# A change to a kernel

A Trainium2 kernel in Tile for eight cores. Each change is traced through the code before it is run; then its result is given, and at the end why.

## The inputs

From the reference program:

~~~python
D_MODEL = 1024
BATCH = 1
SEQ = 512
DEPTH = 2
DA_HEADS = 4
DA_QK_DIM = 64
DA_V_DIM = 2 * DA_QK_DIM
DA_WIDTH = DA_HEADS * DA_V_DIM
Q_BLOCK = 128
HG_HEADS = 4
HG_K = 128
HG_V = 128
HG_KW = HG_HEADS * HG_K
HG_WIDTH = HG_HEADS * HG_V
HG_CHUNK = 64
SG_GROUPS = 8
SG_CHUNK = 128
SG_WIDTH = D_MODEL
SG_GROUP_DIM = SG_WIDTH // SG_GROUPS
REL_BUCKETS = 32
REL_MAX_DIST = 128
D_FF = -(-8 * D_MODEL // (3 * 256)) * 256
N_EVEN = (DEPTH + 1) // 2
N_ODD = DEPTH // 2
EVEN_SPLITS = (DA_WIDTH, DA_WIDTH, DA_WIDTH, HG_KW, HG_KW, HG_KW, HG_WIDTH, HG_WIDTH)
EVEN_IN = sum(EVEN_SPLITS)
ODD_IN = 2 * SG_WIDTH
EPS = 1e-6
kernel_name = 'hybrid_diffattn_hgrn2_sgu_encoder'
_drawn_inputs = setup_float32
def setup_float32(seed: int = 0) -> dict:
    key = jax.random.key(0)
    ks = jax.random.split(key, 22)
    def nrm(k, shape, scale):
        return jax.random.normal(k, shape, jnp.float32) * scale
    return {
        'x': nrm(ks[0], (BATCH, SEQ, D_MODEL), 1.0),
        'rel_bias': nrm(ks[1], (REL_BUCKETS, DA_HEADS), 0.5),
        'norm_mix': 1.0 + nrm(ks[2], (DEPTH, D_MODEL), 0.02),
        'norm_ffn': 1.0 + nrm(ks[3], (DEPTH, D_MODEL), 0.02),
        'norm_final': 1.0 + nrm(ks[4], (D_MODEL,), 0.02),
        'w_in_even': nrm(ks[5], (N_EVEN, D_MODEL, EVEN_IN), D_MODEL ** -0.5),
        'w_out_even': nrm(ks[6], (N_EVEN, DA_WIDTH + HG_WIDTH, D_MODEL), (DA_WIDTH + HG_WIDTH) ** -0.5),
        'lambda_q1': nrm(ks[7], (N_EVEN, DA_QK_DIM), 0.1),
        'lambda_k1': nrm(ks[8], (N_EVEN, DA_QK_DIM), 0.1),
        'lambda_q2': nrm(ks[9], (N_EVEN, DA_QK_DIM), 0.1),
        'lambda_k2': nrm(ks[10], (N_EVEN, DA_QK_DIM), 0.1),
        'da_subln': 1.0 + nrm(ks[11], (N_EVEN, DA_V_DIM), 0.02),
        'hg_lb_fwd': nrm(ks[12], (N_EVEN, HG_KW), 0.1),
        'hg_lb_bwd': nrm(ks[13], (N_EVEN, HG_KW), 0.1),
        'hg_norm': 1.0 + nrm(ks[14], (N_EVEN, HG_V), 0.02),
        'w_in_odd': nrm(ks[15], (N_ODD, D_MODEL, ODD_IN), D_MODEL ** -0.5),
        'sg_norm': 1.0 + nrm(ks[16], (N_ODD, SG_WIDTH), 0.02),
        'sg_w': nrm(ks[17], (N_ODD, SG_GROUPS, SG_CHUNK, SG_CHUNK), SG_CHUNK ** -0.5),
        'sg_b': 1.0 + nrm(ks[18], (N_ODD, SG_GROUPS, SG_CHUNK), 0.1),
        'w_out_odd': nrm(ks[19], (N_ODD, SG_WIDTH, D_MODEL), SG_WIDTH ** -0.5),
        'w_ffn_in': nrm(ks[20], (DEPTH, D_MODEL, 2 * D_FF), D_MODEL ** -0.5),
        'w_ffn_out': nrm(ks[21], (DEPTH, D_FF, D_MODEL), D_FF ** -0.5),
    }
def setup_float32(seed=0):
    import zlib
    import numpy as np
    out = dict(_drawn_inputs(seed))
    spreads = {}
    factors = {'norm_ffn': 3.325,
     'norm_final': 23.544,
     'lambda_q2': 6.661,
     'lambda_k2': 8.0,
     'da_subln': 4.415,
     'hg_norm': 6.483,
     'sg_norm': 106.75,
     'lambda_q1': 64.0,
     'lambda_k1': 64.0,
     'sg_b': 21.487}
    for name, (base, spread) in spreads.items():
        noise = np.random.default_rng([zlib.crc32(name.encode()), seed]).standard_normal(out[name].shape)
        drawn = base * np.exp(spread * noise) if base else spread * noise
        out[name] = __import__('jax').numpy.asarray(drawn.astype(out[name].dtype))
    for name, factor in factors.items():
        out[name] = (out[name] * factor).astype(out[name].dtype)
    return out
def setup_inputs():
    return {k: jnp.asarray(v).astype(jnp.bfloat16) for k, v in setup_float32(0).items()}
~~~

## The kernel

This version passes the check below. Parts that the changes do not touch are left out, as marked.

~~~python
import contextlib
import numpy as np
import ml_dtypes
import concourse.bass as bass
from concourse import mybir
ALL = ("core_a", "core_b", "hbm")
BF = mybir.dt.bfloat16
F32 = mybir.dt.float32
ACT = mybir.ActivationFunctionType
OP = mybir.AluOpType
AX = mybir.AxisListType
G = [list(range(8))]
# ... lines 13 to 22 left out
def _bucket(rel):
# ... lines 24 to 27 left out
    for i, t in enumerate((12, 16, 23, 32, 46, 64, 91)):
        if n < t:
            return base + 8 + i
    return base + 15
def _scan_matrices():
    M = np.zeros((128, NL), np.float32)
    for li, B in enumerate(LEVELS):
        for t in range(128):
            mid = (t // (2 * B)) * 2 * B + B
            if t >= mid:
                M[mid:t + 1, li * 128 + t] = 1
            else:
                M[t + 1:mid, li * 128 + t] = 1
    for t in range(128):
        M[:t + 1, 7 * 128 + t] = 1
        M[t + 1:, 8 * 128 + t] = 1
    return M
def _block_masks():
    m = np.zeros((128, 5, 32), np.float32)
    for li, B in enumerate((8, 4, 2, 1)):
        for j in range(128):
            for i in range(32):
                jj = j % 32
                if jj // (2 * B) == i // (2 * B) and (jj // B) % 2 == 0 and (i // B) % 2 == 1:
                    m[j, li, i] = 1
    for j in range(128):
# ... lines 54 to 59 stand in the diff
    Mr = M.copy()
    for b in range(9):
        Mr[:, b * 128:(b + 1) * 128] = M[::-1, b * 128:(b + 1) * 128][:, ::-1]
    K = _block_masks()
    Kr = K[::-1, :, ::-1]
    cb = np.zeros((8, 128, CW), np.float32)
    for c in range(8):
        cb[c, :, 0:NL] = M if c % 2 == 0 else Mr
        cb[c, :, NL:NL + 160] = (K if c % 2 == 0 else Kr).reshape(128, 160)
    cs = np.zeros((128, SW), np.float32)
    cs[:, 0:128] = np.eye(128)
    cs[:, 128:256] = np.eye(128)[::-1]
    for b in range(4):
        for p in range(16):
            cs[16 * b + p, 256 + 16 * (3 - b) + p] = 1
            cs[64 + 16 * b + p, 256 + 16 * (3 - b) + p] = 1
    cf = np.zeros((8, 128, 132), np.float32)
    for c in range(8):
        for i in range(128):
            cf[c, i, i % 64] = 1
        cf[c, :, 64:128] = cf[c, :, 0:64]
        cf[c, :, 128] = 1 - c % 2
# ... lines 82 to 92 left out
def kernel(tc, ins, outs):
    nc = tc.nc
    PE, DVE, AC, POOL, SP = nc.tensor, nc.vector, nc.scalar, nc.gpsimd, nc.sync
    out = outs[0][0]
    cb_d, cs_d, cf_d, oh_d = (nc.inline_tensor(a, name=n) for a, n in zip(_constants(), ("k_cb", "k_cs", "k_cf", "k_oh")))
    pid = SP.partition_id()
    par = pid % 2
    head = pid // 2
    x = ins["x"][0]
    with contextlib.ExitStack() as st:
        sb = st.enter_context(tc.sbuf_pool(name="sb", bufs=1))
# ... lines 104 to 112 left out
        tc.keep_in_program_order(AC.preload_act_table_set("natural_log_exp_and_others"))
        cs = sb.tile([128, SW], BF, name="cs")
        AC.dma_start(out=cs[:], in_=cs_d[:, :])
        nrow0 = sb.tile([8, 128], BF, name="nrow0")
        POOL.dma_start(out=nrow0[:], in_=ins["norm_mix"][0].rearrange("(k p) -> k p", p=128))
        nrow = sb.tile([35, 128], BF, name="nrow")
        POOL.dma_start(out=nrow[0:16, :], in_=ins["norm_mix"][:, :].rearrange("l (k p) -> (l k) p", p=128))
        oh = sb.tile([32, 1280], BF, name="oh")
        rb = sb.tile([32, 1], BF, name="rb")
        POOL.dma_start(out=rb[:], in_=ins["rel_bias"][:, :])
        POOL.dma_start(out=nrow[16:32, :], in_=ins["norm_ffn"][:, :].rearrange("l (k p) -> (l k) p", p=128))
        POOL.dma_start(out=nrow[32:33, :], in_=ins["hg_norm"][:, :])
        POOL.dma_start(out=nrow[33:34, :], in_=ins["da_subln"][:, :])
        POOL.dma_start(out=nrow[34:35, :], in_=ins["sg_norm"][:, :])
        lamt = sb.tile([128, 4, 64], BF, name="lamt")
        for i, n in enumerate(("lambda_q1", "lambda_k1", "lambda_q2", "lambda_k2")):
            POOL.dma_start(out=lamt[:, i, :], in_=ins[n][0].partition_broadcast(128))
        xt = []
        xr = x.rearrange("(b p) d -> b p d", p=128)
        for a in range(4):
            t = [par * 3, par + 1, 2 - par, 3 - par * 3][a]
            xa = bg.tile([128, 1024], BF, name=f"x{a}", tag="ev")
            SP.dma_start(out=xa[:], in_=xr[bass.ds(t, 1)].squeeze(0))
            xt.append(xa[:])
        W = ins["w_in_even"][0].rearrange("(k p) n -> p k n", p=128)
        win = sb.tile([128, 8, 896], BF, name="win", tag="win")
        wtok, wch = win[:, :, 0:384], win[:, :, 384:896]
        def load_w(dst, off):
            SP.dma_start(out=dst, in_=W[:, :, bass.ds(off, 128)])
        cb = sb.tile([128, CW], BF, name="cb")
        cf = sb.tile([128, 132], F32, name="cf")
        load_w(wtok[:, :, 0:128], 2048 + par * 512 + head * 128)
        load_w(wch[:, :, 0:128], 1536 + head * 128)
        SP.dma_start(out=cb[:], in_=cb_d[bass.ds(pid, 1)].squeeze(0))
        load_w(wtok[:, :, 128:256], 3072 + head * 128)
        SP.dma_start(out=oh[:], in_=oh_d[:, bass.ds(par * 1280, 1280)])
        SP.dma_start(out=cf[:], in_=cf_d[bass.ds(pid, 1)].squeeze(0))
        load_w(wch[:, :, 128:256], 512 + head * 128)
        load_w(wch[:, :, 256:384], 0 + head * 128)
# ... lines 152 to 177 stand in the diff
        P64, P64b = cs[0:64, 256:320], cs[64:128, 256:320]
        fold, foldp = cf[:, 0:64], cf[:, 0:128]
        m0, m1 = cf[:, 128:129], cf[:, 129:130]
        nlow = sb.tile([2, 1], F32, name="nlow")
        DVE.tensor_scalar(nlow[:], I[0:2, 1:2], -1.0, None, OP.mult)
        halves = sb.tile([128, 3, 3, 128], BF, name="halves")
        half_k, half_q = halves[:, 0], halves[:, 1]
        for l, B in enumerate((64, 32, 16)):
            for z in range(2):
                POOL.memset(halves[:, 2, l].rearrange("p (n z b) -> p n z b", z=2, b=B)[:, :, z], 1.0 - z)
        for i in range(2):
            POOL.tensor_scalar(halves[:, i], halves[:, 2], cf[:, 130 + i:131 + i], cf[:, 129 - i:130 - i], OP.mult, OP.add)
        onesf = sb.tile([64, 128], F32, name="onesf")
        POOL.memset(onesf[:], 1.0)
        nhalf = sb.tile([128, 64], F32, name="nhalf")
        DVE.memset(nhalf[:], -0.5)
        neg1 = sb.tile([128, 1], F32, name="neg1")
        DVE.memset(neg1[:], -1.0)
        ones128 = sb.tile([128, 128], BF, name="ones128")
        DVE.memset(ones128[:], 1.0)
        onesb = ones128[:, 0:1]
        one1 = sb.tile([1, 128], BF, name="one1")
        DVE.memset(one1[:], 1.0)
        def warm(n, r=1):
            w = bank("warm")
            rhs = ones128[:].unsqueeze(1).broadcast_to([128, r, 128])
            for i in range(n):
                tc.keep_in_program_order(PE.matmul(w[:, 0:128 * r].rearrange("p (r t) -> p r t", r=r), lhsT=ones128[:], rhs=rhs, start=True, stop=True))
        def rstd_of(ms, name, eps=True):
            w = ms.shape[-1]
            r = sb.tile([ms.shape[0], w], F32, name=name)
            if eps:
                POOL.tensor_scalar(r[:], ms, EPS, None, OP.add)
                ms = r[:]
            POOL.tensor_tensor(r[:], ms, nhalf[0:ms.shape[0], 0:w], OP.pow)
# ... lines 213 to 215 left out
        def rstd_act(ms, out_, tmp):
            AC.activation(tmp, ms, ACT.Ln, bias=epst[0:ms.shape[0]])
            AC.activation(out_, tmp, ACT.Exp, scale=-0.5)
        def sig(dst, src, n, name, tag=None):
            e = wk.tile([128, n], BF, name=name + "e", tag="sge")
            AC.activation(e[:], src, ACT.Exp, scale=-1.0)
# ... lines 222 to 224 left out
            AC.activation(dst, l[:], ACT.Exp, scale=-1.0)
# ... lines 226 to 228 left out
        PE.transpose(pt[:, 0:8], nrow0[:], I[0:8, 0:8])
# ... lines 230 to 232 left out
        for a in range(4):
# ... lines 234 to 243 left out
            for h in range(2):
                tp = bank("tp")
                for k in range(4):
                    PE.matmul(tp[:, k * 128:(k + 1) * 128], lhsT=xt[a][:, h * 512 + k * 128:h * 512 + (k + 1) * 128], rhs=dr[:], start=True, stop=True)
# ... lines 248 to 256 left out
        payA = sb.tile([128, 8, 4, 16], BF, name="payA")
        payB = sb.tile([128, 8, 4, 16], BF, name="payB")
        pz = bank("pz")
        for a in range(4):
            z = pz[:, a * 128:(a + 1) * 128]
            for k in range(8):
                PE.matmul(z, lhsT=hnT[:, k, a * 128:(a + 1) * 128], rhs=wtok[:, k, 0:128], start=k == 0, stop=k == 7)
        def chan(lo, n, name):
            p = bank(name)
            for k in range(8):
                PE.matmul(p[:, 0:n], lhsT=wch[:, k, lo:lo + 128], rhs=hnT[:, k, 0:n], start=k == 0, stop=k == 7)
            return p
        def tok(lo, tiles, name):
            p = bank(name)
            for a in range(tiles):
                for k in range(8):
                    PE.matmul(p[:, a * 128:(a + 1) * 128], lhsT=hnT[:, k, a * 128:(a + 1) * 128], rhs=wtok[:, k, lo:lo + 128], start=k == 0, stop=k == 7)
# ... lines 274 to 284 left out
        PE.transpose(pt[:, 0:35], nrow[:], I[0:35, 0:35])
        DVE.tensor_copy(gT[:], pt[:, 0:35])
        gmix1, gffn = gT[:, 8:16], [gT[:, 16:24], gT[:, 24:32]]
        hgc = gT[:, 32:33]
        subc = sb.tile([128, 1], F32, name="subc")
        DVE.tensor_scalar(subc[:], gT[:, 33:34], 0.8, None, OP.mult)
        bd = nc.dram_tensor("bd_scr", [1408], BF)
        brow = sb.tile([1, 1408], BF, name="brow", tag="wfo2")
        POOL.memset(brow[:, 1280:1408], 0.0)
        for lo, hi in ((0, 512), (512, 1024), (1024, 1280)):
            pb = bank("pb")
            PE.matmul(pb[0:1, 0:hi - lo], lhsT=rb[:], rhs=oh[:, lo:hi], start=True, stop=True)
            DVE.tensor_copy(brow[:, lo:hi], pb[0:1, 0:hi - lo])
        SP.dma_start(out=bd[:], in_=brow[0])
        hank = sb.tile([128, 5, 128], BF, name="hank")
        bap = bd[:]
        hank_src = bass.AP(bap.tensor, bap.offset, [[1, 128], [256, 5], [1, 128]])
        SP.dma_start(out=hank[:], in_=hank_src)
        xown = sb.tile([128, 512], BF, name="xown")
        xo = x.rearrange("(b r p) (h f) -> r h b p f", b=4, p=16, h=2)
        for h in range(2):
            SP.dma_start(out=xown[64 * h:64 * h + 64, :], in_=xo[bass.ds(pid, 1)].squeeze(0)[h])
# ... lines 307 to 316 stand in the diff
        dq = sb.tile([128, 256], BF, name="dq")
        E = sb.tile([128, 9, 4, 128], BF, name="E", tag="wfo1")
        def decays(c):
            for a in range(4):
                pd = bank2("pd")
                PE.matmul(pd[:, 0:384], lhsT=lT[:, a, :], rhs=MT[:, c * 384:(c + 1) * 384], start=True, stop=True)
                AC.activation(E[:, 3 * c:3 * c + 3, a, :], pd[:, 0:384].rearrange("p (l i) -> p l i", l=3), ACT.Exp, scale=-1.0)
        lz = wk.tile([128, 512], F32, name="lz", tag="sgl")
        AC.activation(lz[:], ez[:], ACT.Ln, bias=1.0)
        fz = wk.tile([128, 512], BF, name="fz", tag="sge")
        AC.activation(fz[:], lz[:], ACT.Exp, scale=-1.0)
        decays(0)
        DVE.tensor_tensor(kk[:].rearrange("p a i -> p (a i)"), ez[:], fz[:], OP.mult)
        kT = sb.tile([128, 512], BF, name="kT", tag="s2")
        tk = bank("tk", BF)
        for a in range(4):
            PE.transpose(tk[:, a * 128:(a + 1) * 128], kk[:, a, :], I)
        DVE.tensor_copy(kT[:], tk[:, 0:512])
        decays(1)
        sq = wk.tile([128, 512], BF, name="sq", tag="act")
        sig(sq[:], pq[:], 512, "sq")
        DVE.tensor_tensor(qT[:], sq[:], pq[:], OP.mult)
# ... lines 339 to 350 left out
        smaj = lambda ap: ap.rearrange("p (b R t) -> p b R t", b=2, R=8)
        km = sb.tile([128, 3, 512], BF, name="km")
        qm = sb.tile([128, 3, 512], BF, name="qm")
        for m_, t_, h_ in ((km, kT, half_k), (qm, qT, half_q)):
            for l in (2, 0, 1):
                (POOL if l == 2 else DVE).tensor_tensor(m_[:, l].rearrange("p (a i) -> p a i", a=4), r4(t_), h_[:, l, :].unsqueeze(1).broadcast_to([128, 4, 128]), OP.mult)
# ... lines 357 to 365 left out
        POOL.tensor_tensor(Kx[:, 7], Ef[:, 8], kT[:], OP.mult)
        DVE.tensor_tensor(Qx[:, 6], Ef[:, 6], qT[:], OP.mult)
        POOL.tensor_tensor(Qx[:, 7], Ef[:, 7], qT[:], OP.mult)
# ... lines 369 to 374 left out
        POOL.tensor_scalar(QX[:, 0, :], xq(7, 2), T32[:, 1:2], None, OP.mult)
        POOL.tensor_scalar(QX[:, 2, :], xq(7, 3), T32[:, 2:3], None, OP.mult)
        POOL.tensor_scalar(QX[:, 1, :], QX[:, 2, :], T32[:, 1:2], None, OP.mult)
        le = sb.tile([128, 2, 64], F32, name="le")
        POOL.tensor_tensor(le[:, 0], lamt[:, 0], lamt[:, 1], OP.mult)
        POOL.tensor_tensor(le[:, 1], lamt[:, 2], lamt[:, 3], OP.mult)
# ... lines 381 to 388 left out
        for qa in range(2):
            es, rs = [], []
            ess.append((es, rs))
# ... lines 392 to 394 left out
            for s in range(2):
                pss = bank("pss")
                P = slice(64 * s, 64 * s + 64)
                PE.matmul(pss[:], lhsT=dq[P, qa * 128:(qa + 1) * 128], rhs=dk[P, :], start=True, stop=False)
                PE.matmul(pss[:], lhsT=J, rhs=hank[:, 1 - qa:5 - qa, :], start=False, stop=True)
# ... lines 400 to 406 left out
                es.append(e)
                rs.append(r)
# ... lines 409 to 413 left out
            dgs.append(dg)
        pat = bank2("pat")
        for a in range(4):
            PE.matmul(pat[:, a * 128:(a + 1) * 128], lhsT=xk(0, a), rhs=xq(0, a), start=a == 0, stop=False, skip_group_check=True)
        for l, B in ((1, 64), (2, 32)):
            for a in range(4):
                for q in range(128 // B):
                    s2 = slice(B * q, B * q + B)
                    c2 = slice(a * 128 + B * q, a * 128 + B * q + B)
                    PE.matmul(pat[s2, c2], lhsT=Kx[:, l, c2], rhs=Qx[:, l, c2], start=False, stop=False, skip_group_check=True)
# ... lines 424 to 427 left out
        for l0, l1 in ((4, 5), (0, 4)):
# ... lines 429 to 431 left out
            for lv in range(l0, l1):
                for a in range(4):
                    for q in range(4):
                        s1 = slice(a * 128 + 32 * q, a * 128 + 32 * q + 32)
                        s2 = slice(32 * q, 32 * q + 32)
                        L, R = (kT[:, s1], qT[:, s1]) if lv == 4 else (Kx[:, 3 + lv, s1], Qx[:, 3 + lv, s1])
                        PE.matmul(vm[s2, lv - l0, a, :], lhsT=L, rhs=R, start=True, stop=True)
            DVE.tensor_tensor(msk[:, l0:l1], vm, masks[:, l0:l1, :].unsqueeze(2).broadcast_to([128, n, 4, 32]), OP.mult)
        for half in range(2):
            pc = bank("pc")
            for i in range(3):
                pr = PAIRS[half * 3 + i]
                PE.matmul(pc[:, i * 128:(i + 1) * 128], lhsT=xk(7, pr[0]), rhs=rhsq[pr], start=True, stop=True)
            AC.activation(attc[:, half * 3:half * 3 + 3, :], pc[:, 0:384].rearrange("p (c i) -> p c i", i=128), ACT.Copy)
        pTs = []
        for qa in range(2):
            es, dg = ess[qa][0], dgs[qa]
            tp = bank("tpp")
            for k in range(4):
                for s_ in range(2):
                    PE.matmul(tp[:, k * 128:(k + 1) * 128], lhsT=es[s_][:, k * 128:(k + 1) * 128], rhs=dg[:, s_], start=s_ == 0, stop=s_ == 1)
            pT = wk.tile([128, 4, 128], BF, name="pT", tag="pT")
            pTs.append(pT)
            for h in range(2):
                H = slice(2 * h, 2 * h + 2)
                src = tp[:].rearrange("p (k q) -> p k q", k=4)[:, H]
                if h == 0:
                    DVE.tensor_copy(pT[:, H], src)
                else:
                    AC.activation(pT[:, H], src, ACT.Copy)
        DVE.tensor_tensor(payA[:, :, 2:4, :].rearrange("p R b t -> p b R t"), smaj(pgs[:]), smaj(sg[:]), OP.mult)
        pa4 = pat[:].rearrange("p (a i) -> p a i", a=4)
        for l in (4, 0, 1, 2, 3):
            for q in range(4):
                s2 = slice(32 * q, 32 * q + 32)
                PE.matmul(pa4[s2, :, s2], lhsT=I[:, s2], rhs=msk[:, l], start=False, stop=l == 3, skip_group_check=True)
# ... lines 468 to 470 left out
        for b in range(4):
            o_ = po[:, b * 128:(b + 1) * 128]
            for a in range(b):
                PE.matmul(o_, lhsT=itok[:, a, :], rhs=attc[:, PAIRS.index((a, b)), :], start=a == 0, stop=False)
            PE.matmul(o_, lhsT=itok[:, b, :], rhs=attT[:, b, :], start=b == 0, stop=True)
        DVE.tensor_copy(payB[:, :, 0:2, :].rearrange("p R b t -> p b R t"), smaj(po[:, 0:256]))
        AC.activation(payB[:, :, 2:4, :].rearrange("p R b t -> p b R t"), smaj(po[:, 256:512]), ACT.Copy)
        for qa in range(2):
            pv = bank2("pv")
            for k in range(4):
                PE.matmul(pv[:, 0:128], lhsT=vtok[:, k, :], rhs=pTs[qa][:, k, :], start=k == 0, stop=k == 3)
            DVE.tensor_copy(payA[:, :, qa, :], pv[:, 0:128].rearrange("p (R t) -> p R t", R=8))
        for p, _ in reversed(pools):
# ... lines 484 to 488 left out
        fl = lambda t: t[:].rearrange("p R b t -> p R (b t)")
        with tc.collective(replica_groups=G, shared_outs=[gA[:], gB[:]], sems=2) as cc:
            ra, rb_ = cc.sems
            i1 = cc.remote_dma_broadcast_einops(fl(gB), fl(payB), remote_sem=rb_, rearrange="R p S f -> S p R f")
            i2 = cc.remote_dma_broadcast_einops(fl(gA), fl(payA), remote_sem=ra, rearrange="R p S f -> S p R f")
            cc.wait_inc(rb_, i1, acquire=[gB[:]])
            cc.wait_inc(ra, i2, acquire=[gA[:]])
        oT = sb.tile([128, 8, 64], BF, name="oT")
        b4 = lambda ap: ap.rearrange("p h (b t) -> p h b t", b=4)
        def rev(ap):
# ... lines 499 to 501 left out
            return bass.AP(ap.tensor, ap.offset + st_ * (n - 1), d)
# ... lines 503 to 512 left out
        for u in range(2):
            tc.keep_in_program_order(AC.activation(b4(sqo[:, 0:256].rearrange("p (h t) -> p h t", h=4))[:, :, 2 * u:2 * u + 2, :], src_a[u], ACT.Square))
# ... lines 515 to 522 left out
        for u, src, gc in both:
            U = slice(256 * u, 256 * u + 256)
            PE.matmul(pso[u][:, 0:256], lhsT=ones128[:], rhs=sqo[:, U], start=True, stop=True)
            tc.keep_in_program_order(AC.activation(rso[:, U], pso[u][:, 0:256], ACT.Ln, scale=1.0 / 128, bias=epst[:]))
        for u, src, gc in both:
            U = slice(256 * u, 256 * u + 256)
            tc.keep_in_program_order(AC.activation(rsb[:, U], rso[:, U], ACT.Exp, scale=-0.5))
            DVE.scalar_tensor_tensor(oT[:, 4 * u:4 * u + 4, :].rearrange("p h t -> p (h t)"), src[:].rearrange("p h t -> p (h t)"), gc, rsb[:, U], OP.mult, OP.mult)
        def proj_begin(res):
            ps_ = [bank("op0"), bank("op1")]
            for u in range(2):
                for i, r in enumerate(res):
                    PE.matmul(ps_[u][:, 0:256], lhsT=I, rhs=r[:, 256 * u:256 * u + 256], start=i == 0, stop=False, skip_group_check=True)
            return ps_
        def proj_steps(p, steps, last, after0=None, between=None):
            n = len(steps)
            def one(i, u):
                l, w = steps[i]
                for h in range(2):
                    PE.matmul(p[u][64 * h:64 * h + 64, 0:256], lhsT=l, rhs=w[:, 512 * h + 256 * u:512 * h + 256 * u + 256], start=False, stop=last and i == n - 1, skip_group_check=True)
            if last:
                for u in range(2):
                    for i in range(n):
                        one(i, u)
                        if u == 1 and between is not None and i in (n // 2 - 1, n // 2 + 1):
                            between(int(i > n // 2))
                    if u == 0 and after0 is not None:
                        after0()
            else:
                for i in range(n):
                    for u in range(2):
                        one(i, u)
        def square_sum(p, name):
            junk = wk.tile([128, 512], BF, name=name + "j", tag="junk")
            s = sb.tile([128, 2], F32, name=name + "s")
            for u in range(2):
                AC.activation(junk[:, 256 * u:256 * u + 256], p[u][:, 0:256], ACT.Square, scale=1.0 / 32, accum_out=s[:, u:u + 1])
            pp = bank("rpp")
            for u in range(2):
                tc.keep_in_program_order(PE.matmul(pp[:, 0:1], lhsT=foldp, rhs=s[:, u:u + 1], start=u == 0, stop=u == 1))
            return pp[:, 0:1]
        class Spread:
            def __init__(self, p, name, g):
                self.p, self.name, self.gv = p, name, g.rearrange("p (h j) -> p j h", h=2)
                self.hi = wk.tile([128, 512], BF, name=name + "hi", tag="hi")
                self.mine = wk.tile([128, 4, 128], BF, name=name + "m", tag="mine")
            def evac(self, u):
                for j in (2 * u, 2 * u + 1):
                    c0 = 128 * (j % 2)
                    tc.keep_in_program_order(DVE.tensor_copy(self.hi[:, 128 * j:128 * j + 128], self.p[u][:, c0:c0 + 128]))
            def turn(self, j):
# ... lines 574 to 593 stand in the diff
                name = self.name
                pp = square_sum(self.p, name)
# ... lines 596 to 602 stand in the diff
                pp = bank("npp")
                tc.keep_in_program_order(PE.matmul(pp[0:2, 0:64], lhsT=onesf[:, 0:2], rhs=sd[:], start=True, stop=True))
                h = sb.tile([2, 64], BF, name=name + "rh")
                DVE.tensor_copy(h[:], pp[0:2, 0:64])
# ... lines 607 to 623 stand in the diff
                pp = bank("npp")
                tc.keep_in_program_order(PE.matmul(pp[:, 0:64], lhsT=onesf[0:64], rhs=sd[:], start=True, stop=True))
# ... lines 626 to 635 stand in the diff
            proj_steps(p, steps, True, after0=lambda: sp.evac(0), between=sp.turn)
# ... lines 637 to 685 stand in the diff
                    for gu in range(2):
                        for h in range(2):
                            mm(tiles(banks[2 * c + gu][:]), lhsT=W[:, j + 4 * h, 352 * gu + 128 * c:352 * gu + 128 * c + 128], rhs=piece(ev, j, h), start=j == 0 and h == 0, stop=j == 3 and h == 1)
# ... lines 689 to 695 stand in the diff
                for z in range(2):
                    for g in range(2):
                        b0 = 64 * z + 32 * g
                        mm(tiles(banks[5][b0:b0 + 32, 0:256]), lhsT=W[:, j + 4 * h, 352 * g + 320:352 * g + 352], rhs=piece(ev, j, h)[:, 4 * z:4 * z + 4], start=i == 0, stop=i == 7)
            for i, (j, h) in enumerate(JH):
                for g in range(2):
                    mm(tiles(banks[4][64 * g:64 * g + 64, :]), lhsT=W[:, j + 4 * h, 352 * g + 256:352 * g + 320], rhs=piece(ev, j, h), start=i == 0, stop=i == 7)
            raf = ra[:].rearrange("p R t -> p (R t)")
            p = None
            for c in range(3):
                m = 96 if c == 2 else 128
                pg, pu = banks[2 * c], banks[2 * c + 1]
                t = wk.tile([128, 512], F32, name="ft", tag="ft")
                tu = wk.tile([128, 512], BF, name="tu", tag="tu")
                def scaled(dst, src, r_):
                    tc.keep_in_program_order(DVE.tensor_tensor(dst, src, r_, OP.mult))
                if c == 2:
                    for z in range(2):
                        Z = slice(256 * z, 256 * z + 256)
                        for q, dst in enumerate((t, tu)):
                            b0 = 64 * z + 32 * q
                            scaled(dst[64:96, Z], pu[b0:b0 + 32, 0:256], raf[b0:b0 + 32, Z])
                n = 64 if c == 2 else 128
                scaled(t[0:n, :], pg[0:n, :], raf[0:n, :])
                sl = wk.tile([128, 512], BF, name="sl", tag="sl")
                AC.activation(sl[0:m, :], t[0:m, :], ACT.Silu)
                src = (pg, slice(64, 128)) if c == 2 else (pu, slice(0, 128))
                scaled(tu[0:n, :], src[0][src[1], :], raf[src[1], :])
# ... lines 724 to 737 stand in the diff
                    return proj_spread(p, steps, *nxt)
                else:
                    proj_steps(p, steps, True)
            return p
        sgw = sb.tile([128, 128], BF, name="sgw")
        POOL.dma_start(out=sgw[:], in_=ins["sg_w"][0, 0])
        sgb = sb.tile([1, 128], BF, name="sgb")
        POOL.dma_start(out=sgb[:], in_=ins["sg_b"][0])
        gfin = sb.tile([128, 512], BF, name="gfin")
        for h in range(2):
            POOL.dma_start(out=gfin[64 * h:64 * h + 64, :], in_=ins["norm_final"][512 * h:512 * h + 512].partition_broadcast(64))
        swT = sb.tile([128, 128], BF, name="swT")
# ... lines 750 to 770 stand in the diff
        ur_ = wk.tile([128, 512], F32, name="ur_", tag="ft")
        tc.keep_in_program_order(DVE.tensor_tensor(N4(vr_[:]), N4(pvv[:]), nat(ra[:]), OP.mult))
        AC.activation(vT[:], vr_[:], ACT.Gelu)
        tc.keep_in_program_order(AC.preload_act_table_set("natural_log_exp_and_others"))
        vq = wk.tile([128, 512], BF, name="vq", tag="hn")
        tc.keep_in_program_order(DVE.tensor_tensor(vq[:], vT[:], vT[:], OP.mult))
        vts = wk.tile([128, 512], BF, name="vts", tag="xc")
        tc.keep_in_program_order(DVE.tensor_scalar(vts[:], vT[:], gT[:, 34:35], None, OP.mult))
        pss_ = bank("pvs")
        for b in range(4):
            PE.matmul(pss_[:, b:b + 1], lhsT=vq[:, b * 128:(b + 1) * 128], rhs=onesb, start=True, stop=True)
        vss = sb.tile([128, 4], F32, name="vss")
        tc.keep_in_program_order(DVE.tensor_copy(vss[:], pss_[:, 0:4]))
        pvt = bank("pvt", BF)
        for b in range(4):
            PE.transpose(pvt[:, b * 128:(b + 1) * 128], vts[:, b * 128:(b + 1) * 128], I)
        warm(7, 4)
        vg = sb.tile([128, 4, 128], BF, name="vg", tag="s2")
# ... lines 789 to 800 stand in the diff
        AC.activation(vs1[:], vs1[:], ACT.Ln, scale=1.0 / 1024, bias=epst[:])
        tc.keep_in_program_order(AC.activation(vr[:], vs1[:], ACT.Exp, scale=-0.5))
        tc.keep_in_program_order(AC.activation(uT[:], ur_[:], ACT.Gelu))
        pgt = bank("pgate")
        PE.matmul(pgt[:].rearrange("c (b p) -> c b p", b=4), lhsT=one1[:, 0:128], rhs=sgb[:].unsqueeze(1).broadcast_to([1, 4, 128]), start=True, stop=False, skip_group_check=True)
        for b in range(4):
            vn = wk.tile([128, 128], BF, name="vn", tag="vn")
            DVE.tensor_scalar(vn[:], vg[:, b, :], vr[:, b:b + 1], None, OP.mult)
            PE.matmul(pgt[:, b * 128:(b + 1) * 128], lhsT=vn[:], rhs=swT[:], start=False, stop=b == 3, skip_group_check=True)
        warm(6, 4)
# ... lines 811 to 823 stand in the diff
        pgf = wk.tile([128, 512], F32, name="pgf", tag="ft")
        for u in range(2):
            U = slice(256 * u, 256 * u + 256)
            DVE.tensor_tensor(pgf[:, U], p[u][:, 0:256], gfin[:, U], OP.mult)
        r = sb.tile([128, 2], F32, name="fr")
        rstd_act(pp, r[:, 0:1], r[:, 1:2])
        hn = wk.tile([128, 512], BF, name="hnf", tag="hi")
        fin = sb.tile([128, 8, 512], BF, name="fin", tag="hn")
        ov = out.rearrange("(b R p) (h f) -> h b p R f", b=4, R=8, h=2)
        with tc.collective(replica_groups=G, shared_outs=[fin[0:64], fin[64:128]], sems=2) as cc:
            incs = []
            for h in range(2):
                H = slice(64 * h, 64 * h + 64)
                if h == 0:
                    DVE.tensor_scalar(hn[H], pgf[H], r[H, 0:1], None, OP.mult)
                else:
                    AC.activation(hn[H], pgf[H], ACT.Copy, scale=r[H, 0:1])
                incs.append(cc.remote_dma_broadcast_einops(fin[H], hn[H], remote_sem=cc.sems[h], repeat="R p f -> S p R f"))
            for h in range(2):
                cc.wait_inc(cc.sems[h], incs[h], acquire=[fin[64 * h:64 * h + 64]])
        for h in range(2):
            for b in range(4):
                r0 = 64 * h + 16 * b
                (SP, AC)[b % 2].dma_start(out=ov[h, b], in_=fin[r0:r0 + 16])
~~~

## The check

Each version is built for the chip and then run in the instruction-level simulator with its race detector on. The run must end, and the outputs must be finite and agree with the reference within bounds. A version can fail by a data race, a semaphore race, a deadlock, NaN or inf, wrong values, a read of memory that it has not written, or a refusal by the build. The simulator fills memory that was never written with NaN and refuses most reads of bytes that still belong to an earlier tile. Tile gives a tile its slot at its first write; tiles of one tag take their slots in the order in which the code first writes them, while other ready work may be reordered; a deadlock over slots is found when the kernel is built. The race detector takes semaphore waits and drains, with what follows from them, as order. Queue order serves between TensorE's matmuls and transposes, except in the row-tile case below; on another engine it does not order a compute instruction's write after an earlier compute instruction's read, whatever the distance. It also counts as data races, when nothing orders them, two engines on one PSUM bank and 32-partition quadrant, reads included; two matmuls from different row tiles of one tiling mode into one bank and quadrant; and two Pool instructions in which different Q7 cores both read or both write the same 16 partitions, the cores being counted from each operand's start partition. A wait on an engine's compute instruction covers its earlier compute instructions. Most reads of SBUF or PSUM bytes last written under another tensor's name are refused, padding included.

## Change 1, to the kernel above

~~~diff
--- before.py
+++ after.py
@@ -54,6 +54,7 @@
         m[j, 4, j % 32] = 1
     return m
 CW = NL + 160
+PRE = 7
 SW = 128 + 128 + 64
 def _constants():
     M = _scan_matrices()
@@ -152,26 +153,41 @@
         load_w(wtok[:, :, 256:384], 1024 + head * 128)
         load_w(wch[:, :, 384:512], 3584 + head * 128)
         wfi = [None, None]
-        def load_wfi(l, gate=None, part=(0, 2)):
-            if wfi[l] is None:
-                wfi[l] = sb.tile([128, 8, 704], BF, name=f"wfi{l}", tag=("wfi", "win")[l])
-            w = wfi[l]
+        wts, queue, after_entry = {}, [], []
+        def weight(name, shape, tag):
+            if name not in wts:
+                wts[name] = sb.tile(shape, BF, name=name, tag=tag)
+            return wts[name]
+        def enqueue(cost, name, shape, tag, part, src):
+            queue.append((cost, lambda: part(weight(name, shape, tag)), src))
+        def wfi_pieces(l):
             Wf = ins["w_ffn_in"][l].rearrange("(k p) n -> p k n", p=128)
-            for h in range(*part):
-                if gate is not None and h == part[0]:
-                    tc.keep_in_program_order(POOL.tensor_copy(w[0:1, 0, 352 * h:352 * h + 1], gate))
-                tc.keep_in_program_order(SP.dma_start(out=w[:, :, 352 * h:352 * h + 352], in_=Wf[:, :, bass.ds(pid * 352 + 2816 * h, 352)]))
-        wfo = [[None] * 3, [None] * 3]
-        def load_wfo(l, c, gate=None, part=(0, 4)):
+            for h in range(2):
+                for q in range(2):
+                    enqueue(1.1, f"wfi{l}", [128, 8, 704], ("wfi", "win")[l], lambda w, h=h, q=q: w[:, 4 * q:4 * q + 4, 352 * h:352 * h + 352],
+                            Wf[:, 4 * q:4 * q + 4, bass.ds(pid * 352 + 2816 * h, 352)])
+        def wfo_pieces(l, c):
             m = 96 if c == 2 else 128
-            if wfo[l][c] is None:
-                wfo[l][c] = sb.tile([128, 8, 1024], BF, name=f"wfo{l}{c}", tag=f"wfo{c}")
-            w = wfo[l][c]
             Wo = ins["w_ffn_out"][l].rearrange("(r f) n -> f r n", r=8)
-            for q in range(*part):
-                if gate is not None and q == part[0]:
-                    tc.keep_in_program_order(POOL.tensor_copy(w[0:1, 2 * q, 0:1], gate))
-                tc.keep_in_program_order(SP.dma_start(out=w[0:m, 2 * q:2 * q + 2], in_=Wo[c * 128:c * 128 + m, 2 * q:2 * q + 2]))
+            for q in range(8):
+                enqueue(0.6 if c == 2 else 0.8, f"wfo{l}{c}", [128, 8, 1024], f"wfo{c}", lambda w, q=q: w[0:m, q:q + 1], Wo[c * 128:c * 128 + m, q:q + 1])
+        def slot(budget, gate=None):
+            first = gate is not None
+            while queue and queue[0][0] <= budget + 0.01:
+                cost, part, src = queue.pop(0)
+                budget -= cost
+                dst = part()
+                if first:
+                    tc.keep_in_program_order(POOL.tensor_copy(dst[0:1, 0, 0:1], gate))
+                    first = False
+                tc.keep_in_program_order(SP.dma_start(out=dst, in_=src))
+        @contextlib.contextmanager
+        def collective(**kw):
+            with tc.collective(replica_groups=G, **kw) as cc:
+                for f in after_entry:
+                    slot(*f)
+                after_entry.clear()
+                yield cc
         MT = cb[:, 0:NL]
         masks = cb[:, NL:NL + 160].rearrange("p (l i) -> p l i", i=32)
         I, J = cs[:, 0:128], cs[:, 128:256]
@@ -307,10 +323,19 @@
         woe = sb.tile([128, 8, 1024], BF, name="woe", tag="wo")
         for q in range(2):
             SP.dma_start(out=woe[:, 4 * q:4 * q + 4], in_=ins["w_out_even"][0].rearrange("(k p) n -> p k n", p=128)[:, 4 * q:4 * q + 4])
-        load_wfi(0)
-        wuv = sb.tile([128, 8, 256], BF, name="wuv")
         Wd = ins["w_in_odd"][0].rearrange("(k p) n -> p k n", p=128)
-        load_wfo(0, 0, part=(0, 3))
+        wfi_pieces(0)
+        for c in range(3):
+            wfo_pieces(0, c)
+        for o in (128, 0):
+            for q in range(2):
+                enqueue(0.73, "wuv", [128, 8, 256], "wuv", lambda w, o=o, q=q: w[:, 4 * q:4 * q + 4, o:o + 128], Wd[:, 4 * q:4 * q + 4, bass.ds(pid * 128 + 8 * o, 128)])
+        for q in range(8):
+            enqueue(0.8, "woo", [128, 8, 1024], "wo", lambda w, q=q: w[:, q:q + 1], ins["w_out_odd"][0].rearrange("(k p) n -> p k n", p=128)[:, q:q + 1])
+        wfi_pieces(1)
+        for c in range(3):
+            wfo_pieces(1, c)
+        slot(4.4 + PRE * 0.8)
         r4 = lambda t: t[:].rearrange("p (a i) -> p a i", a=4)
         qT = sb.tile([128, 512], BF, name="qT", tag="s0")
         dk = sb.tile([128, 512], BF, name="dk", tag="s1")
@@ -574,20 +599,21 @@
                 ptr = bank(f"gt{j}", BF)
                 PE.transpose(ptr[:, 0:128], self.hi[:, 128 * j:128 * j + 128], I)
                 tc.keep_in_program_order(DVE.tensor_tensor(self.mine[:, j, :].rearrange("p (h t) -> p h t", h=2), ptr[:, 0:128].rearrange("p (h t) -> p h t", h=2), self.gv[:, j, :].unsqueeze(2).broadcast_to([128, 2, 64]), OP.mult))
-            def send(self, loads):
+            def send(self, now, later):
                 name, mine = self.name, self.mine
                 self.evac(1)
                 self.turn(2)
                 self.turn(3)
                 ev = [bg.tile([128, 8, 128], BF, name=f"{name}e{q}", tag="ev") for q in range(4)]
-                with tc.collective(replica_groups=G, shared_outs=[e[:] for e in ev], sems=4) as cc:
+                with collective(shared_outs=[e[:] for e in ev], sems=4) as cc:
                     incs = []
                     for q in range(4):
                         if q == 3:
-                            loads(mine[0:1, 3, 0:1])
+                            slot(now, mine[0:1, 3, 0:1])
                         incs.append(cc.remote_dma_broadcast_einops(ev[q][:], mine[:, q, :], remote_sem=cc.sems[q], repeat="R p f -> S p R f"))
                     for q in range(4):
                         cc.wait_inc(cc.sems[q], incs[q], acquire=[ev[q][:]])
+                after_entry.append((later, mine[0:1, 3, 0:1]))
                 warm(2, 4)
                 return (self.hi,), ev
             def norm(self):
@@ -596,7 +622,7 @@
                 s2 = sb.tile([128, 1], F32, name=name + "q")
                 tc.keep_in_program_order(DVE.tensor_scalar(s2[:], pp, EPS, None, OP.add))
                 self.r1 = rstd_of(s2[:], name + "t", eps=False)
-            def send_row(self, loads):
+            def send_row(self, now, later):
                 name = self.name
                 sd = sb.tile([64, 64], F32, name=name + "sd")
                 DVE.tensor_scalar(sd[:], fold[0:64], self.r1[0:64], None, OP.mult)
@@ -607,17 +633,18 @@
                 r = sb.tile([2, 64], BF, name=name + "r")
                 DVE.scalar_tensor_tensor(r[:], h[:], nlow[:], pp[0:2, 0:64], OP.mult, OP.add)
                 self.rows = wk.tile([2, 8, 64], BF, name=name + "rw", tag="sgl")
-                with tc.collective(replica_groups=G, shared_outs=[self.rows[:]], sems=1) as cc:
+                with collective(shared_outs=[self.rows[:]], sems=1) as cc:
+                    slot(now, r[0:1, 0:1])
                     inc = cc.remote_dma_broadcast_einops(self.rows[:], r[:], remote_sem=cc.sems[0], repeat="R p f -> S p R f")
-                    loads(r[0:1, 0:1])
                     cc.wait_inc(cc.sems[0], inc, acquire=[self.rows[:]])
+                after_entry.append((later, r[0:1, 0:1]))
             def spread_row(self):
                 pp = bank("rap")
                 tc.keep_in_program_order(PE.matmul(pp[:].rearrange("p (R t) -> p R t", R=8), lhsT=ones128[0:2, :], rhs=self.rows[:], start=True, stop=True))
                 ra = sb.tile([128, 8, 64], F32, name=self.name + "ra", tag="ra")
                 AC.activation(ra[:].rearrange("p R t -> p (R t)"), pp[:], ACT.Copy)
                 return ra
-            def send_rstd(self, loads):
+            def send_rstd(self, now, later):
                 name = self.name
                 sd = sb.tile([64, 64], F32, name=name + "sd")
                 DVE.tensor_scalar(sd[:], fold[0:64], self.r1[0:64], None, OP.mult)
@@ -626,10 +653,11 @@
                 r = sb.tile([128, 64], F32, name=name + "r")
                 DVE.tensor_copy(r[:], pp[:, 0:64])
                 ra = sb.tile([128, 8, 64], F32, name=name + "ra", tag="ra")
-                with tc.collective(replica_groups=G, shared_outs=[ra[:]], sems=1) as cc:
+                with collective(shared_outs=[ra[:]], sems=1) as cc:
                     inc = cc.remote_dma_broadcast_einops(ra[:], r[:], remote_sem=cc.sems[0], repeat="R p f -> S p R f")
-                    loads(r[0:1, 0:1])
+                    slot(now, r[0:1, 0:1])
                     cc.wait_inc(cc.sems[0], inc, acquire=[ra[:]])
+                after_entry.append((later, r[0:1, 0:1]))
                 return ra
         def proj_spread(p, steps, name, g):
             sp = Spread(p, name, g)
@@ -637,49 +665,13 @@
             return sp
         def piece(ev, j, h):
             return ev[j][:, :, 64 * h:64 * h + 64]
-        woo = [None]
-        def load_woo(gate, part):
-            if woo[0] is None:
-                woo[0] = sb.tile([128, 8, 1024], BF, name="woo", tag="wo")
-            for q in range(*part):
-                if q == part[0]:
-                    tc.keep_in_program_order(POOL.tensor_copy(woo[0][0:1, 2 * q, 0:1], gate))
-                tc.keep_in_program_order(SP.dma_start(out=woo[0][:, 2 * q:2 * q + 2], in_=ins["w_out_odd"][0].rearrange("(k p) n -> p k n", p=128)[:, 2 * q:2 * q + 2]))
-        def load_wuv(o, gate):
-            tc.keep_in_program_order(POOL.tensor_copy(wuv[0:1, 0, o:o + 1], gate))
-            tc.keep_in_program_order(SP.dma_start(out=wuv[:, :, o:o + 128], in_=Wd[:, :, bass.ds(pid * 128 + 8 * o, 128)]))
         def ffn(l, sp, nxt):
-            def loads_e(g):
-                if l == 0:
-                    load_wfo(0, 1, gate=g, part=(2, 4))
-                else:
-                    load_wfo(1, 0, gate=g, part=(1, 3))
-            def loads_r(g):
-                if l == 0:
-                    load_wfo(0, 2, gate=g)
-                else:
-                    load_wfo(1, 0, gate=g, part=(3, 4))
-                    load_wfo(1, 1, gate=g, part=(0, 2))
-            def loads_act(c, g):
-                if l == 0:
-                    if c == 0:
-                        load_wuv(128, g)
-                    elif c == 1:
-                        load_wuv(0, g)
-                        load_woo(g, (0, 1))
-                    else:
-                        load_woo(g, (1, 3))
-                elif c == 0:
-                    load_wfo(1, 1, gate=g, part=(2, 4))
-                elif c == 1:
-                    load_wfo(1, 2, gate=g, part=(2, 4))
-            res, ev = sp.send(loads_e)
-            tc.keep_in_program_order(AC.preload_act_table_set("silu_and_others"))
+            res, ev = sp.send(3.2, 0)
             banks = [bank(f"f{i}") for i in range(6)]
             def mm(*a, **k):
                 tc.keep_in_program_order(PE.matmul(*a, skip_group_check=True, **k))
             tiles = lambda t: t.rearrange("m (R t) -> m R t", t=64)
-            W = wfi[l]
+            W = wts[f"wfi{l}"]
             JH = [(j, h) for j in range(4) for h in range(2)]
             for c in range(2):
                 for j in range(4):
@@ -689,7 +681,7 @@
                         if c == 0 and j == 0 and gu == 0:
                             sp.norm()
                     if c == 0 and j == 1:
-                        sp.send_row(loads_r)
+                        sp.send_row(0.8, 4.8)
                     if c == 1 and j == 0:
                         ra = sp.spread_row()
             for i, (j, h) in enumerate(JH):
@@ -724,14 +716,15 @@
                 act = wk.tile([128, 512], BF, name="act", tag="act")
                 tc.keep_in_program_order(DVE.tensor_tensor(act[0:m, :], tu[0:m, :], sl[0:m, :], OP.mult))
                 ga = sb.tile([128, 8, 64], BF, name=f"ga{c}", tag=f"s{5 + c}")
-                with tc.collective(replica_groups=G, shared_outs=[ga[0:m]], sems=1) as cc:
+                with collective(shared_outs=[ga[0:m]], sems=1) as cc:
                     (recv,) = cc.sems
                     inc = cc.remote_dma_broadcast_einops(ga[0:m], act[0:m, :].rearrange("p (R t) -> p R t", R=8), remote_sem=recv, rearrange="R p S f -> S p R f")
-                    loads_act(c, act[0:1, 0:1])
+                    slot(0.8 if c < 2 or l == 0 else 9, act[0:1, 0:1])
                     cc.wait_inc(recv, inc, acquire=[ga[0:m]])
+                after_entry.append(((2.2, 0.8, 2.4)[c], act[0:1, 0:1]))
                 if c == 0:
                     p = proj_begin(res)
-                steps = [(ga[0:m, R, :], wfo[l][c][0:m, R, :]) for R in range(8)]
+                steps = [(ga[0:m, R, :], wts[f"wfo{l}{c}"][0:m, R, :]) for R in range(8)]
                 if c < 2:
                     proj_steps(p, steps, False)
                 elif nxt is not None:
@@ -750,21 +743,20 @@
         pt = bank("psw", BF)
         PE.transpose(pt[:, 0:128], sgw[:], I)
         DVE.tensor_copy(swT[:], pt[:, 0:128])
-        load_wfo(0, 0, gate=payA[0:1, 0, 0, 0:1], part=(3, 4))
-        load_wfo(0, 1, gate=payA[0:1, 0, 0, 0:1], part=(0, 2))
+        slot(0.8 * (12 - PRE), payA[0:1, 0, 0, 0:1])
         p = proj_begin([xown])
         sp = proj_spread(p, [(oT[:, k, :], woe[:, k, :]) for k in (4, 5, 6, 7, 0, 1, 2, 3)], "fa_", gffn[0])
         sp = ffn(0, sp, ("od_", gmix1))
-        res, ev = sp.send(lambda g: load_woo(g, (3, 4)))
+        res, ev = sp.send(0, 0)
         nat = lambda ap: ap.rearrange("p R (b t) -> p b R t", b=4)
         N4 = lambda ap: ap.rearrange("p (b R t) -> p b R t", b=4, R=8)
         pvv, puu = bank("pvv"), bank("puu")
         sp.norm()
         for v, j in ((1, 0), (0, 0), (1, 1), (1, 2), (1, 3), (0, 1), (0, 2), (0, 3)):
             if v and j == 1:
-                ra = sp.send_rstd(lambda g: (load_wfo(1, 0, gate=g, part=(0, 1)), load_wfo(1, 2, gate=g, part=(0, 1))))
+                ra = sp.send_rstd(0.8, 1.6)
             for h in range(2):
-                tc.keep_in_program_order(PE.matmul(N4((puu, pvv)[v][:]), lhsT=wuv[:, j + 4 * h, 128 * v:128 * v + 128], rhs=nat(piece(ev, j, h)), start=j == 0 and h == 0, stop=j == 3 and h == 1))
+                tc.keep_in_program_order(PE.matmul(N4((puu, pvv)[v][:]), lhsT=wts["wuv"][:, j + 4 * h, 128 * v:128 * v + 128], rhs=nat(piece(ev, j, h)), start=j == 0 and h == 0, stop=j == 3 and h == 1))
         vT = sb.tile([128, 512], BF, name="vT", tag="s0")
         uT = sb.tile([128, 512], BF, name="uT", tag="s1")
         vr_ = wk.tile([128, 512], F32, name="vr_", tag="ft")
@@ -789,12 +781,12 @@
         DVE.tensor_copy(vg[:], pvt[:, 0:512].rearrange("p (b c) -> p b c", b=4))
         tc.keep_in_program_order(DVE.tensor_tensor(N4(ur_[:]), N4(puu[:]), nat(ra[:]), OP.mult))
         vsa = sb.tile([128, 8, 4], F32, name="vsa")
-        with tc.collective(replica_groups=G, shared_outs=[vsa[:]], sems=1) as cc:
+        with collective(shared_outs=[vsa[:]], sems=1) as cc:
             (recv,) = cc.sems
             inc = cc.remote_dma_broadcast_einops(vsa[:], vss[:], remote_sem=recv, repeat="R p f -> S p R f")
-            load_wfi(1, gate=vss[0:1, 0:1], part=(0, 1))
-            load_wfo(1, 2, gate=vss[0:1, 0:1], part=(1, 2))
+            slot(0.8, vss[0:1, 0:1])
             cc.wait_inc(recv, inc, acquire=[vsa[:]])
+        after_entry.append((2.2, vss[0:1, 0:1]))
         vs1 = sb.tile([128, 4], F32, name="vs1")
         DVE.tensor_reduce(vs1[:], vsa[:].rearrange("p R b -> p b R"), AX.X, OP.add)
         vr = sb.tile([128, 4], F32, name="vr")
@@ -811,13 +803,14 @@
         gpay = sb.tile([128, 8, 64], BF, name="gpay", tag="s3")
         DVE.tensor_tensor(nat(gpay[:]), N4(pgt[:]), N4(uT[:]), OP.mult)
         ggot = sb.tile([128, 8, 64], BF, name="ggot", tag="s4")
-        with tc.collective(replica_groups=G, shared_outs=[ggot[:]], sems=1) as cc:
+        with collective(shared_outs=[ggot[:]], sems=1) as cc:
             (recv,) = cc.sems
             inc = cc.remote_dma_broadcast_einops(ggot[:], gpay[:], remote_sem=recv, rearrange="R p S f -> S p R f")
-            load_wfi(1, gate=gpay[0:1, 0, 0:1], part=(1, 2))
+            slot(1.1, gpay[0:1, 0, 0:1])
             cc.wait_inc(recv, inc, acquire=[ggot[:]])
+        after_entry.append((1.1, gpay[0:1, 0, 0:1]))
         p = proj_begin(res)
-        sp = proj_spread(p, [(ggot[:, k, :], woo[0][:, k, :]) for k in range(8)], "fb_", gffn[1])
+        sp = proj_spread(p, [(ggot[:, k, :], wts["woo"][:, k, :]) for k in range(8)], "fb_", gffn[1])
         p = ffn(1, sp, None)
         tc.keep_in_program_order(AC.preload_act_table_set("natural_log_exp_and_others"))
         pp = square_sum(p, "fin")
~~~

### Trace

**Step 1, the diff in order.**
- `PRE = 7` is a new module constant.
- `load_wfi` and `load_wfo` become `queue`, `weight`, `enqueue`, `slot` and a wrapper `collective`. Tags are wfi, win and wfo0 to wfo2. Weight DMAs stay on SP, and the gate copy stays on POOL.
- The startup loads become a full enqueue of wfi0, wfo00 to wfo02, wuv, woo (tag wo), wfi1 and wfo10 to wfo12, followed by `slot(4.4 + PRE * 0.8)`.
- `send`, `send_row` and `send_rstd` take two budgets each. In `send_row` the load moves in front of the broadcast.
- `load_woo`, `load_wuv`, the `loads_*` functions and the Silu table preload go away.
- The act collective takes `slot(0.8 if c < 2 or l == 0 else 9, ...)` and defers `(2.2, 0.8, 2.4)[c]`. Weights are found through `wts`.
- The payA gate, the od_ stage, and the vsa and ggot collectives get budgets.

**Step 2, the slot rule.** The loop is `while queue and queue[0][0] <= budget + 0.01`, with `budget -= cost`. It pops only from the head, and an unspent remainder is lost when the call ends. What is loaded when therefore follows from arithmetic alone. The first call has 4.4 + 5.6 = 10.0. Four wfi0 pieces at 1.1 leave 5.6, and seven wfo00 pieces (q 0 to 6) leave about 0. The payA call has 0.8 × 5 = 4.0 and takes wfo00 q7 and wfo01 q0 to q3.

**Step 3, closures and operands.** Do the lambdas bind late? `h=h, q=q` and `o=o, q=q` are default arguments, while `m` and `name` are locals of one call each, so every piece keeps its own values. The gate writes `dst[0:1, 0, 0:1]`. Every `dst` is three-dimensional ([128,4,352], [m,1,1024], [128,4,128]), so the index is legal. The gates (payA, mine, r, act, vss, gpay) are SBUF tiles, which POOL may read; the Trainium skill's PSUM page keeps GpSimd out of PSUM only. The DMA follows the copy onto the same bytes, a write-after-write that Tile orders.

**Step 4, layer 0 by hand.**
- `sp.send(3.2, 0)`: `after_entry` is empty. At q == 3, 3.2 takes wfo01 q4 to q7.
- `send_row(0.8, 4.8)`: the entry budget of 0 takes nothing. 0.8 takes wfo02 q0, and the remaining 0.2 is lost.
- act c=0: entry 4.8 takes wfo02 q1 to q7 (4.2). The head is then wuv at 0.73, above 0.61. `slot(0.8)` takes one wuv piece.
- act c=1: entry 2.2 takes three wuv pieces (2.19). `slot(0.8)` takes woo q0.
- act c=2: entry 0.8 takes woo q1, and `slot(0.8)` takes woo q2.

Every projection of layer 0 has its eight rows: wfo00 and wfo01 were full before c=0, and wfo02 was filled at c=0. Layer 0 is complete.

**Step 5, deferred gates and slots.** Could a gate kept for the next collective block its own tag? The act tile of c=0 is read by POOL inside the c=1 collective, after the c=1 act tile is written. With one buffer the c=1 act tile would have to wait for that read. However, `pTs.append(pT)` keeps two `wk` tiles of tag pT alive in code order until the pv loop, so `wk` likely has at least two buffers; its definition is among the left-out lines. With two, act c=2 waits for act c=0, whose last read precedes it. The gates from `mine` carry budget 0 and read nothing. gpay (s3), r and vss are not overwritten before their deferred read in the printed lines.

**Step 6, the odd layer.**
- `sp.send(0, 0)`: entry 2.4 takes woo q3 to q5, then 0 takes nothing.
- `send_rstd(0.8, 1.6)`: entry 0 takes nothing, and 0.8 takes woo q6.
- vsa: entry 1.6 takes woo q7 and leaves 0.8. The head is wfi1 at 1.1, above 0.81. `slot(0.8, vss...)` also takes nothing for the same reason.
- ggot: entry 2.2 takes wfi1 h=0 (both q). `slot(1.1)` takes h=1 q0.

wuv was complete after layer 0's c=1 entry, and woo has all eight rows before the ggot projection reads `wts["woo"][:, k, :]`. Tag wo is free, since woe's last reader is the even projection.

**Step 7, layer 1.**
- `sp.send(3.2, 0)`: entry 1.1 takes wfi1 h=1 q1, so wfi1 is complete before `W = wts[f"wfi{l}"]`. At q == 3, 3.2 takes wfo10 q0 to q3.
- `send_row(0.8, 4.8)`: entry 0 takes nothing, and 0.8 takes wfo10 q4.
- act c=0: entry 4.8 takes wfo10 q5, q6, q7 and wfo11 q0, q1, q2, six pieces at 0.8. `slot(0.8)` takes wfo11 q3. wfo10 is complete for the c=0 projection.
- act c=1: entry 2.2 takes wfo11 q4 and q5, leaving 0.6. The head costs 0.8, above 0.61, so it stops. `slot(0.8)` takes wfo11 q6.

Seven rows of wfo11 have been issued, 0 to 6. Does the c=1 projection need the eighth?

**Step 8, following that question.** The lines after the collective are `steps = [(ga[0:m, R, :], wts[f"wfo{l}{c}"][0:m, R, :]) for R in range(8)]` and `proj_steps(p, steps, False)`. At i = 7 the matmul takes `w[:, 512 * h + 256 * u:...]` from wfo11 row 7 as its moving operand. The only writer of row 7 is piece q7, still at the head of the queue. It is popped at entry to the c=2 collective, where `after_entry` holds (0.8, act): exactly one piece.

That write stands later in the code than the reads, so Tile's tracking makes it a write after them. No wait can make the reads see it. Before the change, wfo11 was loaded as parts (0, 2) in `loads_r` and (2, 4) in `loads_act` at c == 0, so all eight rows were written ahead of c=1.

**Step 9, what row 7 holds.** wfo11 has tag wfo1, shared with E and wfo01. Its slot was last filled there by wfo01 q7, under another tensor's name. The check refuses such a read. The old bytes are finite weights, so NaN is not the form this takes, and the refusal precedes any comparison of values. Rounding does not rescue it: the shortage is 0.2 against a tolerance of 0.01.

**Step 10, the rest.** At c=2, `slot(9)` takes all eight wfo12 pieces (4.8) before its projection, so c=2 is complete. The final collective calls `tc.collective` directly, and the leftover `after_entry` item is never used. Dropping the Silu preload changes no operand; the Trainium skill's ScalarE page says the back end puts a load before each activation that needs one. In `send_row`, r is written before the gate reads it, and the broadcast only reads r, so the swap is harmless.

**Step 11, weighing.** One fault is certain on every schedule: layer 1, c=1 reads wfo11 row 7 before its DMA exists in program order, in bytes of the earlier wfo01. No semaphore or space fault precedes it in the printed lines. The forecast is a refused read of another tile's data.

Verdict before the run: it reads memory that it has not written, or goes out of bounds (chance of passing: 3 in 100).

### Result

The version read memory that it had not written, or went out of bounds.

~~~text
concourse.bass_interp.WorkerFailure: Worker process crashed during simulation: 1 (exit code 1), 2 (exit code 1), 3 (exit code 1), 4 (exit code 1), 5 (exit code 1), 6 (exit code 1), 7 (exit code 1), 8 (exit code 1)
Worker 1 raised RuntimeError: Attempt to read data for sbuf tensor wfo11_1669 (id: 205) accessed memory that's potentially conflicting with
- wfo01_934 (line 159, id: 119)
(The other workers' errors are in this exception's `raised`, and on stderr.)
~~~

## Trying a fix

Steps 7 to 9 found it: wfo11_1669 (id 205) is read in row 7, whose slot bytes still belong to wfo01_934 (id 119, line 159). The deferred 2.2 must become 2.4, so three pieces precede the c == 1 `slot(0.8)`, which then takes q7.

~~~diff
--- before.py
+++ after.py
@@ -722,5 +722,5 @@
                     slot(0.8 if c < 2 or l == 0 else 9, act[0:1, 0:1])
                     cc.wait_inc(recv, inc, acquire=[ga[0:m]])
-                after_entry.append(((2.2, 0.8, 2.4)[c], act[0:1, 0:1]))
+                after_entry.append(((2.4, 0.8, 2.4)[c], act[0:1, 0:1]))
                 if c == 0:
                     p = proj_begin(res)
~~~

In layer 1 the c == 1 entry takes wfo11 q4 to q6 and `slot(0.8)` takes q7. The c == 2 entry then takes wfo12 q0, and `slot(9)` the other seven. In layer 0 the entry still takes three wuv pieces, leaving 0.21. No tile or gate is added. The remaining risk is a fault in the last projections or the race report, which the crash may have hidden; it looks small. Chance of passing: 88 in 100.

The patched version passed the check.

The run confirms that layer 1's c == 1 projection now reads eight loaded rows and that no second fault was hidden; the patched version was not run on a chip. The patch cures the fault and keeps the queue. "must become 2.4" is too strong: 1.6 in the c == 1 `slot` would also buy q6 and q7. It gives up the later issue of q7. Nothing before `steps` yet checks that the named weight has left the queue.

## Why change 1 failed

The queue releases pieces by budget alone, and nothing ties a release to the projection that uses the weight. Tile orders the late write of row 7 after the reads, so no wait can help. The deciding rule is the check's, confirmed by the message: most reads of bytes last written under another tensor's name are refused, and this matmul's read is one of them. That the bytes are row 7 comes from the arithmetic.

The kernel before the change was protected by `load_wfo(1, 1, gate=g, part=(2, 4))` at c == 0. By the code a chip would multiply by layer 0's weights there and give wrong values (not run).

The trace in hindsight. The forecast was right, and by the real cause. Steps 7, 8 and 9 decided it, and they hold. The queue recounted from 10.0 to the end agrees at every call. Step 5 rested on an inference about the left-out `wk` definition. The failing run shows that the build completed, so no slot deadlock stood in the way.

To carry over. When fixed loads at each stage are replaced by a queue drained by budgets, run the budgets by hand to each consumer, counting remainders that are dropped. Confirm that every row it reads was issued earlier in program order.
